# A change to a kernel

A Trainium2 kernel in Tile for eight cores. Each change is traced through the code before it is run; then its result is given, and at the end why.

## The inputs

From the reference program:

~~~python
D_MODEL = 1024
BATCH = 1
SEQ = 1024
DEPTH = 2
MLA_HEADS = 8
QK_NOPE_DIM = 128
QK_ROPE_DIM = 64
V_HEAD_DIM = 128
Q_LORA_RANK = 384
KV_LORA_RANK = 256
ROPE_THETA = 10000.0
Q_BLOCK = 128
FOURIER_GROUPS = 4
FOURIER_GROUP_DIM = 128
FOURIER_WIDTH = FOURIER_GROUPS * FOURIER_GROUP_DIM
EVEN_IN_WIDTH = Q_LORA_RANK + KV_LORA_RANK + QK_ROPE_DIM + FOURIER_WIDTH
EVEN_MIX_WIDTH = MLA_HEADS * V_HEAD_DIM + FOURIER_WIDTH
SGU_CHUNK = 128
SGU_GROUPS = 8
SGU_WIDTH = 2 * D_MODEL
SGU_GROUP_DIM = SGU_WIDTH // SGU_GROUPS
D_FF = ((8 * D_MODEL + 3 * 256 - 1) // (3 * 256)) * 256
N_EVEN = (DEPTH + 1) // 2
N_ODD = DEPTH // 2
DN_ALPHA = (2 * DEPTH) ** 0.25
DN_BETA = (8 * DEPTH) ** -0.25
LN_EPS = 1e-5
RMS_EPS = 1e-6
kernel_name = "hybrid_mla_fnet_sgu_deepnorm_encoder"
~~~

The reference program's inputs, by name, type and shape, before any split over the cores:

~~~text
x: bfloat16 [1, 1024, 1024]
even_w_in: bfloat16 [1, 1024, 1216]
even_q_norm: bfloat16 [1, 384]
even_w_uq: bfloat16 [1, 384, 1536]
even_kv_norm: bfloat16 [1, 256]
even_w_uk: bfloat16 [1, 256, 1024]
even_w_uv: bfloat16 [1, 256, 1024]
even_w_out: bfloat16 [1, 1536, 1024]
odd_w_in: bfloat16 [1, 1024, 4096]
odd_sgu_norm_g: bfloat16 [1, 2048]
odd_sgu_norm_b: bfloat16 [1, 2048]
odd_w_spatial: bfloat16 [1, 8, 128, 128]
odd_b_spatial: bfloat16 [1, 8, 128]
odd_w_out: bfloat16 [1, 2048, 1024]
mix_ln_g: bfloat16 [2, 1024]
mix_ln_b: bfloat16 [2, 1024]
ffn_w_gate: bfloat16 [2, 1024, 2816]
ffn_w_up: bfloat16 [2, 1024, 2816]
ffn_w_down: bfloat16 [2, 2816, 1024]
ffn_ln_g: bfloat16 [2, 1024]
ffn_ln_b: bfloat16 [2, 1024]
~~~

## The kernel

This version passes the check below.

~~~python
import ml_dtypes
import numpy as np
import concourse.bass as bass
import concourse.tile as tile
from concourse import mybir
from concourse.libnrt import PhysicalAddress, get_dma_mask_from_physical, logical_to_physical_core_id
from concourse.replica_groups import get_hbm_peer
BF = mybir.dt.bfloat16
F32 = mybir.dt.float32
F32R = mybir.dt.float32r
ALU = mybir.AluOpType
ACT = mybir.ActivationFunctionType
AX = mybir.AxisListType
P = 128
S = 1024
D = 1024
H = 8
ALPHA = 4.0 ** 0.25
SCALE = 192.0 ** -0.5
def input_shard_spec():
    return {
        "x": (None, ("core_a", "core_b", "hbm"), None),
        "ffn_w_gate": (None, None, "hbm"),
        "ffn_w_up": (None, None, "hbm"),
        "ffn_w_down": (None, "hbm", None),
    }
def _tables():
    inv = 1.0 / (10000.0 ** (np.arange(0, 64, 2, dtype=np.float64) / 64.0))
    ang = np.arange(S, dtype=np.float64)[:, None] * inv[None, :]
    cos, sin = np.cos(ang), np.sin(ang)
    ktab = np.concatenate([cos, sin], axis=1).astype(np.float32)
    p = np.arange(P)
    j, half = p % 32, (p // 32) % 2
    qtab = np.zeros((8, P, 2, P), np.float32)
    for c in range(8):
        t = c * P + np.arange(P)
        qtab[c, :, 0, :] = cos[t][:, j].T
        qtab[c, :, 1, :] = np.where(half == 0, -1.0, 1.0)[:, None] * sin[t][:, j].T
    t = np.arange(S)
    th = 2.0 * np.pi * ((t[:, None] * t[None, :]) % S) / S
    cs, sn = np.cos(th), np.sin(th)
    dft = np.zeros((8, P, 8, 2, P), np.float32)
    for c in range(8):
        k = slice(c * P, (c + 1) * P)
        dft[c, :, :, 0, :] = cs[:, k].reshape(8, P, P).transpose(1, 0, 2)
        dft[c, :, :, 1, :] = sn[:, k].reshape(8, P, P).transpose(1, 0, 2)
    d = np.arange(P)
    td = 2.0 * np.pi * ((d[:, None] * d[None, :]) % P) / P
    nrm = 1.0 / np.sqrt(float(S * P))
    fd = np.concatenate([np.cos(td) * nrm, -np.sin(td) * nrm], axis=1)
    bf = ml_dtypes.bfloat16
    return dict(
        ktab=ktab,
        qtab=qtab.reshape(8 * P, 2 * P),
        dft=dft.reshape(8 * P, 8 * 2 * P).astype(bf),
        fd=fd.astype(bf),
        ident=np.eye(P, dtype=np.float32),
        identb=np.eye(P, dtype=np.float32).astype(bf),
    )
ARRIVE = 16
NFT = 11
DEPTH = 3
RING = (9, 8, 10)
def kernel(tc, ins, outs):
    nc = tc.nc
    out = outs[0]
    tabs = {k: nc.inline_tensor(v, name="tab_" + k) for k, v in _tables().items()}
    sy, ac, gp, ve, pe = nc.sync, nc.scalar, nc.gpsimd, nc.vector, nc.tensor
    pid = gp.partition_id()
    NOSYNC = mybir.DependencyInfo(mybir.DependencyClass.NoSync, mybir.DependencyReason.DATA)
    SYNC = mybir.DependencyInfo(mybir.DependencyClass.Sync, mybir.DependencyReason.DATA)
    def after(ins_, to, kind=None):
        tc.add_manual_dep(ins_.ins, to.ins.name, kind or SYNC)
        return ins_
    recent = []
    def ld(gated=True, **kw):
        d = tc.keep_in_program_order(sy.dma_start(**kw))
        if gated:
            if len(recent) >= DEPTH:
                after(d, recent[-DEPTH])
            recent.append(d)
        return d
    import contextlib
    ctx = contextlib.ExitStack()
    with ctx:
        cst = ctx.enter_context(tc.tile_pool(name="cst", bufs=1))
        ring1 = ctx.enter_context(tc.tile_pool(name="ring", bufs=RING[0]))
        act = ctx.enter_context(tc.tile_pool(name="act", bufs=1))
        lnctx = ctx.enter_context(tc.tile_pool(name="ln", bufs=1))
        psm = ctx.enter_context(tc.tile_pool(name="psm", bufs=4, space=bass.MemoryType.PSUM))
        ps_ctx = contextlib.ExitStack()
        psb = ps_ctx.enter_context(tc.tile_pool(name="psb", bufs=2, space=bass.MemoryType.PSUM))
        def big(name="big"):
            return psb.tile([P, 1024], F32, name=name, tag="big")
        def mid(name="mid", dt=F32):
            return psm.tile([P, 512 if dt == F32 else 1024], dt, name=name, tag="mid")
        ev_ctx = contextlib.ExitStack()
        x_sb = cst.tile([P, D], BF, name="x_sb")
        identb = cst.tile([P, P], BF, name="identb")
        ident = cst.tile([P, P], F32, name="ident")
        xch = [[act.tile([P, 512], BF, name=f"xch{i}{hh}") for hh in range(2)] for i in range(4)]
        mixT = act.tile([P, 12, P], BF, name="mixT")
        ev = ev_ctx.enter_context(tc.tile_pool(name="ev", bufs=1, side="right"))
        pre_ctx = contextlib.ExitStack()
        pre = pre_ctx.enter_context(tc.tile_pool(name="pre", bufs=1))
        w_in = ins["even_w_in"][0].rearrange("(k p) c -> p k c", p=P)
        wi_kv = pre.tile([P, 8, 320], BF, name="wi_kv")
        wi_q = pre.tile([P, 8, 384], BF, name="wi_q")
        def slot(k):
            return ring1.tile([P, 2048], BF, name="wr", tag="wr")[:].rearrange("p (k c) -> p k c", k=k)
        w_uk, w_uv = slot(2), slot(2)
        wi_f = [slot(4) for _ in range(2)]
        w_uq = pre.tile([P, 3, 1536], BF, name="w_uq")
        ktab = pre.tile([P, 64], F32, name="ktab")
        qtab = pre.tile([P, 2, P], F32, name="qtab")
        dft = ev.tile([P, 8, 2 * P], BF, name="dft")
        kvg = pre.tile([P, 256], BF, name="kvg")
        qg = pre.tile([P, 384], BF, name="qg")
        fd = ev.tile([P, 2, P], BF, name="fd")
        warm = cst.tile([P, 512], BF, name="warm")
        ve.memset(warm[:], 0.0)
        def keep_warm(n):
            w = mid("warm")
            for _ in range(n):
                tc.keep_in_program_order(pe.matmul(w[:], warm[:, 0:P], warm[:], start=True, stop=True))
        pid_a = ac.partition_id()
        ld(gated=False, out=x_sb[:], in_=ins["x"][0])
        ac.dma_start(out=identb[:], in_=tabs["identb"][:, :])
        ld(gated=False, out=wi_q[:], in_=w_in[:, :, 0:384])
        ac.dma_start(out=ktab[:], in_=tabs["ktab"][bass.ds(pid_a * P, P), :])
        ld(gated=False, out=qg[:], in_=ins["even_q_norm"][0].partition_broadcast(P))
        ld(gated=False, out=ident[:], in_=tabs["ident"][:, :])
        ld(gated=False, out=wi_kv[:], in_=w_in[:, :, 384:704])
        ld(gated=False, out=kvg[:], in_=ins["even_kv_norm"][0].partition_broadcast(P))
        ld(gated=False, out=w_uq[:], in_=ins["even_w_uq"][0].rearrange("(k p) c -> p k c", p=P))
        ld(gated=False, out=w_uk, in_=ins["even_w_uk"][0].rearrange("(k p) c -> p k c", p=P))
        gp.dma_start(out=qtab[:].rearrange("p a b -> p (a b)"), in_=tabs["qtab"][bass.ds(pid * P, P), :])
        neghalf = cst.tile([P, 1], F32, name="neghalf")
        gp.memset(neghalf[:], -0.5)
        eps = cst.tile([P, 1], F32, name="eps")
        gp.memset(eps[:], 1e-5)
        qz = ev.tile([P, H, P], F32R, name="qz")
        gp.memset(qz[:].bitcast(F32), 0.0)
        def rsqrt(dst, src):
            gp.tensor_tensor(out=dst, in0=src, in1=neghalf[:], op=ALU.pow)
        def flat(t):
            return t.rearrange("p a b -> p (a b)")
        def transpose_to(dst3, src, n, ps_name="tp"):
            tp = mid(ps_name, BF)
            for k in range(n):
                pe.transpose(tp[:, k * P:(k + 1) * P], src[:, k * P:(k + 1) * P], identb[:])
            h = n // 2 * P
            ve.tensor_copy(out=flat(dst3)[:, :h], in_=tp[:, :h])
            ve.tensor_copy(out=flat(dst3)[:, h:n * P], in_=tp[:, h:n * P])
        xT = ev.tile([P, 8, P], BF, name="xT")
        keep_warm(6)
        transpose_to(xT[:], x_sb, 8)
        def rms_scale(ps, n, nm, extra):
            sq = pre.tile([P, n], F32, name="sq" + nm)
            ss = pre.tile([P, 1], F32, name="ss" + nm)
            ac.activation(out=sq[:], in_=ps, func=ACT.Square, accum_out=ss[:])
            e = 1.0 / (extra * extra)
            ms = pre.tile([P, 1], F32, name="ms" + nm)
            ve.tensor_scalar(out=ms[:], in0=ss[:], scalar1=e / n, scalar2=1e-6 * e, op0=ALU.mult, op1=ALU.add)
            rs = pre.tile([P, 1], F32, name="rs" + nm)
            rsqrt(rs[:], ms[:])
            return rs
        hq = mid("hq")
        for k in range(8):
            pe.matmul(hq[:, :384], xT[:, k, :], wi_q[:, k, :], start=(k == 0), stop=(k == 7))
        rs_q = rms_scale(hq[:, :384], 384, "q", SCALE)
        cq = pre.tile([P, 384], F32, name="cq")
        ve.scalar_tensor_tensor(out=cq[:], in0=hq[:, :384], scalar=rs_q[:], in1=qg[:], op0=ALU.mult, op1=ALU.mult)
        hkv = mid("hkv")
        for k in range(8):
            pe.matmul(hkv[:, :320], xT[:, k, :], wi_kv[:, k, :], start=(k == 0), stop=(k == 7))
        keep_warm(4)
        tp = mid("cqTp")
        for k in range(3):
            pe.transpose(tp[:, k * P:(k + 1) * P], cq[:, k * P:(k + 1) * P], ident[:])
        cqh = pre.tile([P, 3, P], BF, name="cqh")
        cql = pre.tile([P, 3, P], BF, name="cql")
        tpv = tp[:, :384].rearrange("p (a b) -> p a b", a=3)
        ac.copy(out=cqh[:], in_=tpv)
        ve.tensor_tensor(out=cql[:], in0=tpv, in1=cqh[:], op=ALU.subtract)
        rs_kv = rms_scale(hkv[:, :256], 256, "kv", 1.0)
        pk = ev.tile([P, 384], F32R, name="pk")
        pk_all = ev.tile([P, 8, 384], F32R, name="pk_all")
        vo = ev.tile([P, 1024], BF, name="vo")
        v_all = ev.tile([P, 8, 1024], BF, name="v_all")
        kr2 = pre.tile([P, P], F32, name="kr2")
        kt = pre.tile([P, 4, 32], F32, name="kt")
        t1, t2 = hkv[:, 256:288], hkv[:, 288:320]
        co, si = ktab[:, 0:32], ktab[:, 32:64]
        ve.tensor_tensor(out=kt[:, 0, :], in0=t1, in1=co, op=ALU.mult)
        ve.tensor_tensor(out=kt[:, 1, :], in0=t2, in1=si, op=ALU.mult)
        ve.tensor_tensor(out=kt[:, 2, :], in0=t1, in1=si, op=ALU.mult)
        ve.tensor_tensor(out=kt[:, 3, :], in0=t2, in1=co, op=ALU.mult)
        for o in (0, 64):
            ve.tensor_tensor(out=kr2[:, o:o + 32], in0=kt[:, 0, :], in1=kt[:, 1, :], op=ALU.subtract)
            ve.tensor_tensor(out=kr2[:, o + 32:o + 64], in0=kt[:, 2, :], in1=kt[:, 3, :], op=ALU.add)
        ck = pre.tile([P, 256], F32, name="ck")
        ve.scalar_tensor_tensor(out=ck[:], in0=hkv[:, :256], scalar=rs_kv[:], in1=kvg[:], op0=ALU.mult, op1=ALU.mult)
        tp = mid("ckTp")
        pe.transpose(tp[:, 2 * P:3 * P], kr2[:], ident[:])
        pe.transpose(tp[:, 0:P], ck[:, 0:P], ident[:])
        pe.transpose(tp[:, P:2 * P], ck[:, P:2 * P], ident[:])
        ve.tensor_copy(out=pk[:], in_=tp[:, :384])
        ckb = pre.tile([P, 2, P], BF, name="ckb")
        ac.copy(out=ckb[:].rearrange("p a b -> p (a b)"), in_=tp[:, :256])
        fo = ev.tile([P, 512], BF, name="fo")
        f_all = ev.tile([P, 8, 512], BF, name="f_all")
        agc = contextlib.ExitStack()
        cc = agc.enter_context(tc.collective(replica_groups=[list(range(8))], shared_outs=[pk_all[:], f_all[:], v_all[:]], sems=3))
        i1 = cc.remote_dma_broadcast_einops(pk_all[:], pk[:], remote_sem=cc.sems[0], repeat="R p f -> S p R f")
        ag1 = cc.last_trigger
        after(gp.dma_start(out=w_uv, in_=ins["even_w_uv"][0].rearrange("(k p) c -> p k c", p=P)), ag1, NOSYNC)
        cc.wait_inc(cc.sems[0], i1, acquire=[pk_all[:]])
        w_usw = pre.tile([P, 3, H, 2, 32], BF, name="w_usw")
        uq5 = w_uq[:].rearrange("p k (h c) -> p k h c", h=H)
        w_ur = pre.tile([P, 3, H, 64], BF, name="w_ur")
        for k in range(3):
            gp.tensor_copy(out=w_ur[:, k, :, :], in_=uq5[:, k, :, 128:192])
            ve.tensor_copy(out=w_usw[:, k, :, 0, :], in_=uq5[:, k, :, 160:192])
            ve.tensor_copy(out=w_usw[:, k, :, 1, :], in_=uq5[:, k, :, 128:160])
        qnh = pre.tile([P, H, P], BF, name="qnh")
        qnl = pre.tile([P, H, P], BF, name="qnl")
        for h0 in range(0, H, 4):
            qn = mid("qn")
            for h in range(4):
                n = 0
                for k in range(3):
                    for c in (cqh, cql):
                        pe.matmul(qn[:, h * P:(h + 1) * P], uq5[:, k, h0 + h, 0:128], c[:, k, :], start=(n == 0), stop=(n == 5))
                        n += 1
            qn3 = qn[:].rearrange("p (a b) -> p a b", a=4)
            ac.copy(out=qnh[:, h0:h0 + 4, :], in_=qn3)
            ve.tensor_tensor(out=qnl[:, h0:h0 + 4, :], in0=qn3, in1=qnh[:, h0:h0 + 4, :], op=ALU.subtract)
        w_ukT = pre.tile([P, H, 256], BF, name="w_ukT")
        for h0 in range(0, H, 4):
            tp = mid("ukTp", BF)
            for h in range(4):
                for l in range(2):
                    pe.transpose(tp[:, (h * 2 + l) * P:(h * 2 + l + 1) * P], w_uk[:, l, (h0 + h) * P:(h0 + h + 1) * P], identb[:])
            ve.tensor_copy(out=w_ukT[:, h0:h0 + 4, :].rearrange("p a b -> p (a b)"), in_=tp[:])
        qr = mid("qr")
        for m in range(4):
            for k in range(3):
                pe.matmul(qr[:, m * P:(m + 1) * P], w_ur[:, k, 2 * m:2 * m + 2, :].rearrange("p a b -> p (a b)"), cqh[:, k, :], start=(k == 0), stop=(k == 2))
        qs = mid("qs")
        for m in range(4):
            for k in range(3):
                pe.matmul(qs[:, m * P:(m + 1) * P], w_usw[:, k, 2 * m:2 * m + 2, :, :].rearrange("p a b c -> p (a b c)"), cqh[:, k, :], start=(k == 0), stop=(k == 2))
        qa1 = pre.tile([P, 4, P], F32, name="qa1")
        qa2 = pre.tile([P, 4, P], F32, name="qa2")
        ve.tensor_tensor(out=qa1[:], in0=qr[:].rearrange("p (a b) -> p a b", a=4), in1=qtab[:, 0:1, :].to_broadcast([P, 4, P]), op=ALU.mult)
        ve.tensor_tensor(out=qa2[:], in0=qs[:].rearrange("p (a b) -> p a b", a=4), in1=qtab[:, 1:2, :].to_broadcast([P, 4, P]), op=ALU.mult)
        qz4 = qz[:].rearrange("p (m two) b -> p m two b", two=2)
        ve.tensor_tensor(out=qz4[0:64, :, 0, :], in0=qa1[0:64], in1=qa2[0:64], op=ALU.add)
        ve.tensor_tensor(out=qz4[64:128, :, 1, :], in0=qa1[64:128], in1=qa2[64:128], op=ALU.add)
        qab = ev.tile([P, H, 2, P], F32R, name="qab")
        def q_latent(h0):
            qp = mid("qp")
            for h in range(2):
                for l in range(2):
                    o = (h * 2 + l) * P
                    m = pe.matmul(qp[:, o:o + P], w_ukT[:, h0 + h, l * P:(l + 1) * P], qnh[:, h0 + h, :], start=True, stop=False)
                    if h + l == 0:
                        link(m)
                    m = pe.matmul(qp[:, o:o + P], w_ukT[:, h0 + h, l * P:(l + 1) * P], qnl[:, h0 + h, :], start=False, stop=True)
            chain[0] = m
            ac.copy(out=qab[:, h0:h0 + 2, :, :].rearrange("p a b c -> p (a b c)"), in_=qp[:])
        agvs = []
        def v_own():
            for hh in range(2):
                vp = mid("vown")
                for l in range(2):
                    m = pe.matmul(vp[:], ckb[:, l, :], w_uv[:, l, hh * 512:(hh + 1) * 512], start=(l == 0), stop=(l == 1))
                    if hh + l == 0:
                        link(m)
                chain[0] = m
                v_copy = ac.copy(out=vo[:, hh * 512:(hh + 1) * 512], in_=vp[:])
            iv = cc.remote_dma_broadcast_einops(v_all[:], vo[:], remote_sem=cc.sems[2], repeat="R p f -> S p R f")
            agvs.extend((cc.last_trigger, v_copy))
            cc.wait_inc(cc.sems[2], iv, acquire=[v_all[:]])
        for i, edge in enumerate((ag1, ag1)):
            after(ld(out=wi_f[i], in_=w_in[:, i * 4:i * 4 + 4, 704:1216]), edge)
        rings = [ring1]
        nload = [0]
        def ring_tile():
            i = nload[0] % sum(RING)
            nload[0] += 1
            pool = rings[0 if i < RING[0] else 1 if i < RING[0] + RING[1] else 2]
            return pool.tile([P, 2048], BF, name="wr", tag="wr")
        def load_cols(w, c0, n=256):
            v = ring_tile()[:, :8 * n].rearrange("p (k c) -> p k c", k=8)
            ld(out=v, in_=w.rearrange("(k p) c -> p k c", p=P)[:, :, c0:c0 + n])
            return v
        def load_rows(w, r0, n=2, edge=None):
            v = ring_tile()[:, :n * 1024].rearrange("p (k c) -> p k c", k=n)
            d = ld(out=v, in_=w[r0:r0 + n * P, :].rearrange("(k p) c -> p k c", p=P))
            if edge is not None:
                after(d, edge)
            return v
        def load_all_rows(w, nt):
            return [load_rows(w, c * 2 * P, min(2, nt - 2 * c)) for c in range((nt + 1) // 2)]
        lns = [(nm, li) for nm in ("mix_ln_g", "mix_ln_b", "ffn_ln_g", "ffn_ln_b") for li in range(2)]
        bcs = {key: lnctx.tile([P, D], BF, name="bc_%s%d" % key) for key in lns}
        def row(dst, src, n):
            ld(gated=False, out=dst, in_=src.rearrange("(a n) -> a n", a=1))
            return dst
        def spread_rows():
            stage = row(flat(tb[0:1]), ins["odd_sgu_norm_b"][0], 2048)
            rw = cst.tile([1, D], BF, name="rw")
            seats = [bcs[key][0:1, :] for key in lns[1:]] + [rw[:]]
            for i, (seat, (nm, li)) in enumerate(zip(seats, lns)):
                row(seat, ins[nm][li], D)
                if len(wo_e) < 6:
                    wo_e.append(load_rows(ins["even_w_out"][0], len(wo_e) * 2 * P))
            def run():
              for o in range(0, 2048, 1024):
                gp.partition_broadcast(bnb[:, o:o + 1024], stage[:, o:o + 1024], channels=P)
              for key, seat in zip(lns, seats):
                gp.partition_broadcast(bcs[key][:], seat, channels=P)
            return run
        def sgu_loads():
            ld(out=wsp[:], in_=ins["odd_w_spatial"][0].rearrange("g p q -> p g q"))
            run = spread_rows()
            after(gp.memset(bsr[:], 0.0), agv, NOSYNC)
            ld(gated=False, out=flat(bsr[0:1]), in_=ins["odd_b_spatial"][0].rearrange("(a g) q -> a (g q)", a=1))
            after(gp.memset(one[:], 0.0), agv, NOSYNC)
            gp.memset(one[0:1, :], 1.0)
            return run
        def f_path(hf, half):
            for k in range(half * 4, half * 4 + 4):
                pe.matmul(hf[:], xT[:, k, :], wi_f[half][:, k % 4, :], start=(k == 0), stop=(k == 7))
            if half:
                ac.copy(out=fo[:], in_=hf[:])
                i2 = cc.remote_dma_broadcast_einops(f_all[:], fo[:], remote_sem=cc.sems[1], repeat="R p f -> S p R f")
                cc.wait_inc(cc.sems[1], i2, acquire=[f_all[:]])
                agc.close()
                after(gp.dma_start(out=flat(dft[:]), in_=tabs["dft"][bass.ds(pid * P, P), :]), ag1)
        at_ctx = contextlib.ExitStack()
        at = at_ctx.enter_context(tc.tile_pool(name="at", bufs=2, side="right", reuse_waits="tile"))
        def fourier():
            pq = at.tile([P, 4, 2 * P], BF, name="pq", bufs=1)
            for g in range(4):
                fp = mid("fp")
                for k in range(8):
                    pe.matmul(fp[:, :256], f_all[:, k, g * P:(g + 1) * P], dft[:, k, :], start=(k == 0), stop=(k == 7))
                (ve.tensor_copy if g % 2 else ac.copy)(out=pq[:, g, :], in_=fp[:, :256])
            fy = mid("fy")
            for g in range(4):
                pe.matmul(fy[:, g * P:(g + 1) * P], fd[:, 0, :], pq[:, g, 0:P], start=True, stop=False)
                pe.matmul(fy[:, g * P:(g + 1) * P], fd[:, 1, :], pq[:, g, P:2 * P], start=False, stop=True)
            ve.tensor_copy(out=mixT[:, 8:12, :], in_=fy[:].rearrange("p (a b) -> p a b", a=4))
        chain = [None]
        def link(m):
            if chain[0] is not None:
                after(m, chain[0], NOSYNC)
        prs, pTs = {}, {}
        def scores(h):
            s = big("s")
            for kh in range(2):
                o = s[:, kh * 512:(kh + 1) * 512]
                r = slice(kh * 4, kh * 4 + 4)
                m = pe.matmul(o, qab[:, h, 0, :], pk_all[:, r, 0:P], start=True, stop=False)
                if kh == 0:
                    link(m)
                pe.matmul(o, qab[:, h, 1, :], pk_all[:, r, P:2 * P], start=False, stop=False)
                m = pe.matmul(o, qz[:, h, :], pk_all[:, r, 2 * P:3 * P], start=False, stop=True)
            chain[0] = m
            nm = at.tile([P, 1], F32, name="nm", bufs=3)
            ve.tensor_reduce(out=nm[:], in_=s[:], axis=AX.X, op=ALU.max, negate=True)
            pr = at.tile([P, 1024], BF, name="pr", bufs=3)
            l = at.tile([P, 1], F32, name="l", bufs=3)
            ac.activation(out=pr[:], in_=s[:], func=ACT.Exp, bias=nm[:], scale=1.0, accum_out=l[:])
            ve.reciprocal(out=l[:], in_=l[:])
            dg = at.tile([P, P], BF, name="dg", bufs=3)
            ve.tensor_scalar(out=dg[:], in0=identb[:], scalar1=l[:], scalar2=None, op0=ALU.mult)
            prs[h] = pr, dg
        def weights_T(h):
            pr, dg = prs.pop(h)
            pT = at.tile([P, 8, P], BF, name="pT")
            for kh in range(2):
                tp = mid("pTp")
                for k in range(4):
                    kk = kh * 4 + k
                    m = pe.matmul(tp[:, k * P:(k + 1) * P], pr[:, kk * P:(kk + 1) * P], dg[:], start=True, stop=True)
                    if kk == 0:
                        link(m)
                tpv = tp[:].rearrange("p (a b) -> p a b", a=4)
                if kh == 0:
                    ve.tensor_copy(out=pT[:, 0:4, :], in_=tpv)
                else:
                    ac.copy(out=pT[:, 4:8, :], in_=tpv)
            chain[0] = m
            pTs[h] = pT
        def values(h):
            pT = pTs.pop(h)
            op = mid("op")
            for k in range(8):
                m = pe.matmul(op[:, :P], v_all[:, k, h * P:(h + 1) * P], pT[:, k, :], start=(k == 0), stop=(k == 7))
                if k == 0:
                    link(m)
            chain[0] = m
            ve.tensor_copy(out=mixT[:, h, :], in_=op[:, :P])
        q_latent(0)
        scores(0)
        v_own()
        agv = agvs[0]
        scores(1)
        for h0 in range(2, H, 2):
            q_latent(h0)
        pre_ctx.close()
        rings.append(ctx.enter_context(tc.tile_pool(name="ring2", bufs=RING[1], reuse_waits="tile")))
        sg_ = ctx.enter_context(tc.tile_pool(name="sgu", bufs=1, reuse_waits="tile"))
        wsT = sg_.tile([P, 8, P], BF, name="wsT")
        tb = sg_.tile([P, 16, P], BF, name="tb")
        wsp = sg_.tile([P, 8, P], BF, name="wsp")
        bnb = sg_.tile([P, 2048], BF, name="bnb")
        bsr = sg_.tile([P, 8, P], BF, name="bsr")
        one = sg_.tile([P, P], BF, name="one")
        recent.clear()
        wo_e = [load_rows(ins["even_w_out"][0], i * 2 * P, edge=agvs[1]) for i in range(4)]
        ld(gated=False, out=flat(fd[:]), in_=tabs["fd"][:, :])
        rows = cst.tile([104, P], BF, name="rows")
        for i, nm in enumerate(("mix_ln_g", "mix_ln_b", "ffn_ln_g", "ffn_ln_b")):
            ld(gated=False, out=rows[i * 16:(i + 1) * 16, :], in_=ins[nm].rearrange("l (k p) -> (l k) p", p=P))
        ld(gated=False, out=rows[64:80, :], in_=ins["odd_sgu_norm_g"].rearrange("l (k p) -> (l k) p", p=P))
        spread = sgu_loads()
        scores(2)
        weights_T(0)
        scores(3)
        weights_T(1)
        hf = mid("hf")
        for half in range(2):
            f_path(hf, half)
        values(0)
        for h in range(2, H):
            if h + 2 < H:
                scores(h + 2)
            weights_T(h)
            if h == 4:
                spread()
            if h == 6:
                transpose_to(wsT[:], flat(wsp[:]), 8, "wsTp")
            if h == 5:
                fourier()
            values(h - 1)
        values(H - 1)
        at_ctx.close()
        ps_ctx.close()
        psy = ctx.enter_context(tc.tile_pool(name="psy", bufs=4, space=bass.MemoryType.PSUM, reuse_waits="tile"))
        colT = cst.tile([P, 104], F32, name="colT")
        tp = mid("rowsT", BF)
        pe.transpose(tp[:, :80], rows[:80, :], identb[:80, :80])
        ve.tensor_copy(out=colT[:, :80], in_=tp[:, :80])
        SEGS = ((0, 512), (512, 256), (768, 128), (896, 128))
        def rows_matmul(lhs, ntile, ws, segs=SEGS, late=None):
            order = [t for t in range(ntile) if t != late] + ([] if late is None else [late])
            ys = [psy.tile([P, 512], F32, name="y", tag="y") for _ in segs]
            m = None
            for y, (o, n) in zip(ys, segs):
                prev = m
                for t in order:
                    m = pe.matmul(y[:, :n], lhs[:, t, :], ws[t // 2][:, t % 2, o:o + n], start=(t == order[0]), stop=(t == order[-1]))
                    if prev is not None and t == order[0]:
                        after(m, prev, NOSYNC)
            return ys
        scr = cst.tile([P, 1], F32, name="scr")
        PIECES = ((0, 256), (256, 384), (640, 384))
        def load_table(func):
            tc.keep_in_program_order(ac.activation(out=scr[:], in_=eps[:], func=func))
        def layer_norm(ys, resid, scale, gb, bb, gcol, last=False, fill=None, prep=None):
            r = lnctx.tile([P, D], F32, name="r")
            st = lnctx.tile([P, len(SEGS), 6], F32, name="st")
            for i, (o, n_) in enumerate(SEGS):
                c = slice(o, o + n_)
                if prep is not None and i == 0:
                    prep(0)
                    if last:
                        prep(1)
                elif prep is not None and i == 1 and not last:
                    after(prep(1), stat, NOSYNC)
                if scale == 1.0:
                    ve.tensor_tensor(out=r[:, c], in0=resid[:, c], in1=ys[i][:, :n_], op=ALU.add)
                else:
                    ve.scalar_tensor_tensor(out=r[:, c], in0=resid[:, c], scalar=scale, in1=ys[i][:, :n_], op0=ALU.mult, op1=ALU.add)
                stat = ve.bn_stats(out=st[:, i, :], in_=r[:, c])
            if fill is not None:
                drain = fill()
            elif not last:
                keep_warm(7)
            mv = lnctx.tile([P, 2], F32, name="mv")
            ve.bn_aggr(out=mv[:], in_=flat(st[:]))
            vv = lnctx.tile([P, 1], F32, name="vv")
            rs = lnctx.tile([P, 1], F32, name="rsl")
            if last:
                ac.activation(out=vv[:], in_=mv[:, 1:2], func=ACT.Sqrt, bias=eps[:], scale=1.0)
            else:
                ve.tensor_scalar(out=vv[:], in0=mv[:, 1:2], scalar1=1e-5, scalar2=None, op0=ALU.add)
                rsqrt(rs[:], vv[:])
            if not last:
                nmu = lnctx.tile([P, 1], F32, name="nmu")
                ve.tensor_scalar(out=nmu[:], in0=mv[:, 0:1], scalar1=-1.0, scalar2=None, op0=ALU.mult)
            if last:
                xo = [lnctx.tile([P, n], BF, name=f"xo{i}") for i, (_, n) in enumerate(PIECES)]
                done = None
                for i, (o, n) in enumerate(PIECES):
                    c = slice(o, o + n)
                    a = ve.scalar_tensor_tensor(out=r[:, c], in0=r[:, c], scalar=mv[:, 0:1], in1=gb[:, c], op0=ALU.subtract, op1=ALU.mult)
                    if i == 0:
                        ve.reciprocal(out=rs[:], in_=vv[:])
                    else:
                        after(a, done, NOSYNC)
                    done = ve.scalar_tensor_tensor(out=xo[i][:], in0=r[:, c], scalar=rs[:], in1=bb[:, c], op0=ALU.mult, op1=ALU.add)
                return None, xo
            nh = [lnctx.tile([P, 512], BF, name=f"n{hh}") for hh in range(2)]
            ac.activation(out=nh[1][:, 128:512], in_=r[:, 640:1024], func=ACT.Identity, bias=nmu[:], scale=1.0)
            for dst, src in ((nh[0][:, 0:256], r[:, 0:256]), (nh[0][:, 256:512], r[:, 256:512]), (nh[1][:, 0:128], r[:, 512:640])):
                ve.tensor_scalar(out=dst, in0=src, scalar1=mv[:, 0:1], scalar2=None, op0=ALU.subtract)
            dg = lnctx.tile([P, P], BF, name="dgl")
            ve.tensor_scalar(out=dg[:], in0=identb[:], scalar1=rs[:], scalar2=None, op0=ALU.mult)
            xt = [lnctx.tile([P, 4, P], BF, name=f"xt{hh}", bufs=2) for hh in range(2)]
            tps = [[psy.tile([P, 512], F32, name="lnT", tag="y") for hh in range(2)] for _ in range(2)]
            for k in range(4):
                for hh in range(2):
                    pe.matmul(tps[k // 2][hh][:, k % 2 * P:(k % 2 + 1) * P], nh[hh][:, k * P:(k + 1) * P], dg[:], start=True, stop=True)
            for k in range(4):
                for hh in range(2):
                    src = tps[k // 2][hh][:, k % 2 * P:(k % 2 + 1) * P]
                    j = gcol + hh * 4 + k
                    sc, bi = colT[:, j:j + 1], colT[:, 16 + j:17 + j]
                    if hh:
                        last_a = ac.activation(out=xt[hh][:, k, :], in_=src, func=ACT.Identity, bias=bi, scale=sc)
                    else:
                        edge = ve.tensor_scalar(out=xt[hh][:, k, :], in0=src, scalar1=sc, scalar2=bi, op0=ALU.mult, op1=ALU.add)
            if fill is not None:
                drain(last_a)
            ra = lnctx.tile([P, 1], F32, name="ra")
            after(ve.tensor_scalar(out=ra[:], in0=rs[:], scalar1=ALPHA, scalar2=None, op0=ALU.mult), edge, NOSYNC)
            xr = lnctx.tile([P, D], F32, name="xr")
            for hh in range(2):
                c = slice(hh * 512, (hh + 1) * 512)
                after(ve.scalar_tensor_tensor(out=r[:, c], in0=nh[hh][:], scalar=ra[:], in1=gb[:, c], op0=ALU.mult, op1=ALU.mult), edge, NOSYNC)
                ve.scalar_tensor_tensor(out=xr[:, c], in0=bb[:, c], scalar=ALPHA, in1=r[:, c], op0=ALU.mult, op1=ALU.add)
            return xt, xr
        KORD = [(hh, k) for k in range(4) for hh in range(2)]
        def mm8(o, lhs, rhs):
            for i, (hh, k) in enumerate(KORD):
                pe.matmul(o, lhs(hh, k), rhs(hh, k), start=(i == 0), stop=(i == 7))
        def to_peer(cc, pairs, sem):
            for arm in tc.SwitchCoreId([mybir.EngineType.Pool], n=128):
                peer = get_hbm_peer(arm.pa)
                for dst, src in pairs:
                    cc.remote_dma(dst, src, remote_sem=sem, pid=peer.peer_pid, routing_id=peer.peer_routing_id, dma_engine_mask=peer.peer_dma_mask)
            cc.wait_inc(sem, ARRIVE * len(pairs), acquire=[dst for dst, _ in pairs])
        def sgu_table():
            tps = []
            for c in range(4):
                tp = mid("tbp")
                for j in range(4):
                    t = c * 4 + j
                    pe.matmul(tp[:, j * P:(j + 1) * P], one[:], bsr[:, t // 2, :], start=True, stop=False)
                    pe.matmul(tp[:, j * P:(j + 1) * P], bnb[:, t * P:(t + 1) * P], wsT[:, t // 2, :], start=False, stop=True)
                if c < 2:
                    ac.copy(out=flat(tb[:, c * 4:c * 4 + 4, :]), in_=tp[:])
                tps.append(tp)
            def drain(edge):
                for c in (2, 3):
                    after(ac.copy(out=flat(tb[:, c * 4:c * 4 + 4, :]), in_=tps[c][:]), edge, NOSYNC)
            return drain
        gb, bb = bcs["mix_ln_g", 0], bcs["mix_ln_b", 0]
        y = rows_matmul(mixT, 12, wo_e, late=7)
        ev_ctx.close()
        rings.append(ctx.enter_context(tc.tile_pool(name="ring3", bufs=RING[2], side="right", reuse_waits="tile")))
        pctx = contextlib.ExitStack()
        pair = pctx.enter_context(tc.collective(replica_groups=[list(range(8))], shared_outs=[t[:] for two in xch for t in two], sems=7))
        passed = pair.remote_sem_update_broadcast(pair.sems[6]).ins
        load_table(ACT.Silu)
        x1T, x1 = layer_norm(y, x_sb, ALPHA, gb, bb, 0, fill=sgu_table)
        ffp = ctx.enter_context(tc.tile_pool(name="ffp", bufs=1, reuse_waits="tile"))
        def ffn(xt, xr, li):
            px = [t[:].rearrange("p (k t) -> p k t", k=4) for t in xch[2 * li]]
            pp = xch[2 * li + 1]
            to_peer(pair, [(xch[2 * li][hh][:], flat(xt[hh][:])) for hh in range(2)], pair.sems[3 * li])
            hT = [ffp.tile([P, NFT, P], BF, name="hT" + s) for s in ("o", "p")]
            wg, wu = {}, {}
            def load(c):
                n = min(256, NFT * P - c * 256)
                wg[c] = load_cols(ins["ffn_w_gate"][li], c * 256, n)
                wu[c] = load_cols(ins["ffn_w_up"][li], c * 256, n)
            def half(c, which):
                src = (xt, px)[which]
                nj = wg[c].shape[2] // P
                ps = [mid("gu") for _ in range(2)]
                both = list(zip(ps, (wg[c], wu[c])))
                first = c == 0 and which == 0
                if first:
                    for i, (hh, k) in enumerate(KORD):
                        for m, w in both:
                            pe.matmul(m[:, :P], w[:, hh * 4 + k, :P], src[hh][:, k, :], start=(i == 0), stop=(i == 7))
                for m, w in both:
                    for j in range(first, nj):
                        mm8(m[:, j * P:(j + 1) * P], lambda hh, k: w[:, hh * 4 + k, j * P:(j + 1) * P], lambda hh, k: src[hh][:, k, :])
                sg = ffp.tile([P, 256], F32, name="sg", bufs=2)
                ac.activation(out=sg[:, :nj * P], in_=ps[0][:, :nj * P], func=ACT.Silu)
                ve.tensor_tensor(out=flat(hT[which][:, 2 * c:2 * c + nj, :]), in0=ps[1][:, :nj * P], in1=sg[:, :nj * P], op=ALU.mult)
            for c in range(3):
                load(c)
                half(c, 0)
            for c in range(3):
                half(c, 1)
            for c in range(3, 6):
                load(c)
                half(c, 0)
                half(c, 1)
            wd = load_all_rows(ins["ffn_w_down"][li], NFT)
            gb, bb = bcs["ffn_ln_g", li], bcs["ffn_ln_b", li]
            for hh in range(2):
                (yp,) = rows_matmul(hT[1], NFT, wd, ((hh * 512, 512),))
                pc = ffp.tile([P, 512], BF, name=f"pc{hh}")
                ac.copy(out=pc[:], in_=yp[:])
                to_peer(pair, [(pp[hh][:], pc[:])], pair.sems[3 * li + 1 + hh])
            yo = rows_matmul(hT[0], NFT, wd)
            def prep(hh):
                for eng, o, n in ((ve, 0, 512),) if hh == 0 else ((gp, 768, 256), (ve, 512, 256)):
                    c = slice(o, o + n)
                    p = eng.tensor_tensor(out=xr[:, c], in0=xr[:, c], in1=pp[hh][:, o % 512:o % 512 + n], op=ALU.add)
                return p
            return yo, gb, bb, prep
        y, gb, bb, prep = ffn(x1T, x1, 0)
        load_table(ACT.Gelu)
        x2T, x2 = layer_norm(y, x1, 1.0, gb, bb, 32, prep=prep)
        od_ctx = contextlib.ExitStack()
        od = od_ctx.enter_context(tc.tile_pool(name="od", bufs=1, side="right", reuse_waits="tile"))
        wo_in = ins["odd_w_in"][0]
        v = od.tile([P, 2048], F32, name="v")
        vst = od.tile([P, 4, 6], F32, name="vst")
        for c in range(4):
            vp = mid("vp")
            for j in range(2):
                wt = load_cols(wo_in, 2048 + c * 512 + j * 256)
                mm8(vp[:, j * 256:(j + 1) * 256], lambda hh, k: x2T[hh][:, k, :], lambda hh, k: wt[:, hh * 4 + k, :])
            ac.activation(out=v[:, c * 512:(c + 1) * 512], in_=vp[:], func=ACT.Gelu)
            ve.bn_stats(out=vst[:, c, :], in_=v[:, c * 512:(c + 1) * 512])
        vmv = od.tile([P, 2], F32, name="vmv")
        ve.bn_aggr(out=vmv[:], in_=flat(vst[:]))
        vvv = lnctx.tile([P, 1], F32, name="vv")
        ve.tensor_scalar(out=vvv[:], in0=vmv[:, 1:2], scalar1=1e-5, scalar2=None, op0=ALU.add)
        vrs = lnctx.tile([P, 1], F32, name="rsl")
        rsqrt(vrs[:], vvv[:])
        vn = od.tile([P, 2048], BF, name="vn")
        for c in range(4):
            cc_ = slice(c * 512, (c + 1) * 512)
            ve.tensor_scalar(out=vn[:, cc_], in0=v[:, cc_], scalar1=vmv[:, 0:1], scalar2=vrs[:], op0=ALU.subtract, op1=ALU.mult)
        uT = od.tile([P, 16, P], BF, name="uT")
        mT = od.tile([P, 16, P], BF, name="mT")
        def spatial(c):
            for _ in range(1):
                sp = mid("sp")
                for j in range(4):
                    t = c * 4 + j
                    pe.matmul(sp[:, j * P:(j + 1) * P], vn[:, t * P:(t + 1) * P], wsT[:, t // 2, :], start=True, stop=True)
                for j in range(4):
                    t = c * 4 + j
                    ve.scalar_tensor_tensor(out=mT[:, t, :], in0=sp[:, j * P:(j + 1) * P], scalar=colT[:, 64 + t:65 + t], in1=tb[:, t, :], op0=ALU.mult, op1=ALU.add)
        for c in range(8):
            if c >= 4:
                spatial(c - 4)
            wt = load_cols(wo_in, c * 256)
            up = mid("up")
            for j in range(2):
                mm8(up[:, j * P:(j + 1) * P], lambda hh, k: wt[:, hh * 4 + k, j * P:(j + 1) * P], lambda hh, k: x2T[hh][:, k, :])
            ac.activation(out=flat(uT[:, 2 * c:2 * c + 2, :]), in_=up[:, :256], func=ACT.Gelu)
            for d in (2 * c - 8, 2 * c - 7) if c >= 4 else ():
                ve.tensor_tensor(out=mT[:, 2 * d:2 * d + 2, :], in0=mT[:, 2 * d:2 * d + 2, :], in1=uT[:, 2 * d:2 * d + 2, :], op=ALU.mult)
        wo_o = load_all_rows(ins["odd_w_out"][0], 16)
        gb, bb = bcs["mix_ln_g", 1], bcs["mix_ln_b", 1]
        y = rows_matmul(mT, 16, wo_o)
        od_ctx.close()
        every = ctx.enter_context(tc.tile_pool(name="ot", bufs=1, side="right", reuse_waits="tile"))
        land = [every.tile([P, 7, n], BF, name=f"land{i}") for i, (_, n) in enumerate(PIECES)]
        pid_s = sy.partition_id()
        load_table(ACT.Silu)
        x3T, x3 = layer_norm(y, x2, 1.0, gb, bb, 8)
        y, gb, bb, prep = ffn(x3T, x3, 1)
        load_table(ACT.Sqrt)
        pair.wait_inc(pair.sems[6], passed.remote_sem_inc(), acquire=[xch[0][0][:]])
        pctx.close()
        _, xo = layer_norm(y, x3, 1.0, gb, bb, 40, last=True, prep=prep)
        outr = out[0].rearrange("(r p) d -> p r d", p=P)
        with tc.collective(replica_groups=[list(range(8))], shared_outs=[t[:] for t in land], sems=3) as oc:
            for arm in tc.SwitchCoreId([mybir.EngineType.Pool], n=512):
                rank = arm.logical % 8
                phys = [logical_to_physical_core_id(arm.logical - rank + r, arm.node_id_4, trn_type="TRN2") for r in range(8)]
                masks = [get_dma_mask_from_physical(phys[r], phys[0]) for r in range(8)]
                if rank == 0:
                    oc.wait_entry_barrier(synchronizes=[t[:] for t in land])
                    for i, t in enumerate(land):
                        oc.wait_inc(oc.sems[i], sum(bin(masks[r]).count("1") for r in range(1, 8)), acquire=[t[:]])
                else:
                    to = PhysicalAddress.from_phys(phys[0])
                    for i, t in enumerate(land):
                        oc.remote_dma(t[:, rank - 1, :], xo[i][:], remote_sem=oc.sems[i], pid=to.pnc, routing_id=to.rid, dma_engine_mask=masks[rank])
        with tc.If(pid_s == 0):
            for i, own in ((0, True), (1, True), (0, False), (2, True), (1, False), (2, False)):
                o, n = PIECES[i]
                if own:
                    sy.dma_start(out=outr[:, 0, o:o + n], in_=xo[i][:])
                else:
                    sy.dma_start(out=outr[:, 1:8, o:o + n], in_=land[i][:])
~~~

## The check

Each version is built for the chip and then run in the instruction-level simulator with its race detector on. The run must end, and the outputs must be finite and agree with the reference within bounds. A version can fail by a data race, a semaphore race, a deadlock, NaN or inf, wrong values, a read of memory that it has not written, or a refusal by the build. The simulator fills memory that was never written with NaN and refuses most reads of bytes that still belong to an earlier tile. Tile gives a tile its slot at its first write; tiles of one tag take their slots in the order in which the code first writes them, while other ready work may be reordered; a deadlock over slots is found when the kernel is built.

## Change 1, to the kernel above

~~~diff
--- before.py
+++ after.py
@@ -29,13 +29,6 @@
     ang = np.arange(S, dtype=np.float64)[:, None] * inv[None, :]
     cos, sin = np.cos(ang), np.sin(ang)
     ktab = np.concatenate([cos, sin], axis=1).astype(np.float32)
-    p = np.arange(P)
-    j, half = p % 32, (p // 32) % 2
-    qtab = np.zeros((8, P, 2, P), np.float32)
-    for c in range(8):
-        t = c * P + np.arange(P)
-        qtab[c, :, 0, :] = cos[t][:, j].T
-        qtab[c, :, 1, :] = np.where(half == 0, -1.0, 1.0)[:, None] * sin[t][:, j].T
     t = np.arange(S)
     th = 2.0 * np.pi * ((t[:, None] * t[None, :]) % S) / S
     cs, sn = np.cos(th), np.sin(th)
@@ -51,10 +44,8 @@
     bf = ml_dtypes.bfloat16
     return dict(
         ktab=ktab,
-        qtab=qtab.reshape(8 * P, 2 * P),
         dft=dft.reshape(8 * P, 8 * 2 * P).astype(bf),
         fd=fd.astype(bf),
-        ident=np.eye(P, dtype=np.float32),
         identb=np.eye(P, dtype=np.float32).astype(bf),
     )
 ARRIVE = 16
@@ -116,6 +107,8 @@
         dft = ev.tile([P, 8, 2 * P], BF, name="dft")
         kvg = pre.tile([P, 256], BF, name="kvg")
         qg = pre.tile([P, 384], BF, name="qg")
+        grow = pre.tile([1, 640], BF, name="grow")
+        ones = pre.tile([1, P], BF, name="ones")
         fd = ev.tile([P, 2, P], BF, name="fd")
         warm = cst.tile([P, 512], BF, name="warm")
         ve.memset(warm[:], 0.0)
@@ -126,15 +119,15 @@
         pid_a = ac.partition_id()
         ld(gated=False, out=x_sb[:], in_=ins["x"][0])
         ac.dma_start(out=identb[:], in_=tabs["identb"][:, :])
+        ld(gated=False, out=grow[:, 0:384], in_=ins["even_q_norm"][0].rearrange("(a n) -> a n", a=1))
+        ld(gated=False, out=grow[:, 384:640], in_=ins["even_kv_norm"][0].rearrange("(a n) -> a n", a=1))
         ld(gated=False, out=wi_q[:], in_=w_in[:, :, 0:384])
         ac.dma_start(out=ktab[:], in_=tabs["ktab"][bass.ds(pid_a * P, P), :])
-        ld(gated=False, out=qg[:], in_=ins["even_q_norm"][0].partition_broadcast(P))
-        ld(gated=False, out=ident[:], in_=tabs["ident"][:, :])
         ld(gated=False, out=wi_kv[:], in_=w_in[:, :, 384:704])
-        ld(gated=False, out=kvg[:], in_=ins["even_kv_norm"][0].partition_broadcast(P))
         ld(gated=False, out=w_uq[:], in_=ins["even_w_uq"][0].rearrange("(k p) c -> p k c", p=P))
         ld(gated=False, out=w_uk, in_=ins["even_w_uk"][0].rearrange("(k p) c -> p k c", p=P))
-        gp.dma_start(out=qtab[:].rearrange("p a b -> p (a b)"), in_=tabs["qtab"][bass.ds(pid * P, P), :])
+        ve.memset(ones[:], 1.0)
+        ac.copy(out=ident[:], in_=identb[:])
         neghalf = cst.tile([P, 1], F32, name="neghalf")
         gp.memset(neghalf[:], -0.5)
         eps = cst.tile([P, 1], F32, name="eps")
@@ -165,6 +158,19 @@
             rs = pre.tile([P, 1], F32, name="rs" + nm)
             rsqrt(rs[:], ms[:])
             return rs
+        qtt = pre.tile([P, 2, 4, 32], F32, name="qtt")
+        for i in range(4):
+            ve.tensor_copy(out=qtt[:, 0, i, :], in_=ktab[:, 0:32])
+            ve.tensor_scalar(out=qtt[:, 1, i, :], in0=ktab[:, 32:64], scalar1=1.0 if i % 2 else -1.0, scalar2=None, op0=ALU.mult)
+        tt = big("qtT")
+        for i in range(2):
+            pe.transpose(tt[:, i * P:(i + 1) * P], qtt[:, i, :, :].rearrange("p a b -> p (a b)"), ident[:])
+        ac.copy(out=qtab[:].rearrange("p a b -> p (a b)"), in_=tt[:, :2 * P])
+        gains = big("gains")
+        pe.matmul(gains[:, 0:384], ones[:], grow[:, 0:384], start=True, stop=True)
+        pe.matmul(gains[:, 512:768], ones[:], grow[:, 384:640], start=True, stop=True)
+        ac.copy(out=qg[:], in_=gains[:, 0:384])
+        ac.copy(out=kvg[:], in_=gains[:, 512:768])
         hq = mid("hq")
         for k in range(8):
             pe.matmul(hq[:, :384], xT[:, k, :], wi_q[:, k, :], start=(k == 0), stop=(k == 7))
@@ -174,10 +180,10 @@
         hkv = mid("hkv")
         for k in range(8):
             pe.matmul(hkv[:, :320], xT[:, k, :], wi_kv[:, k, :], start=(k == 0), stop=(k == 7))
-        keep_warm(4)
         tp = mid("cqTp")
         for k in range(3):
             pe.transpose(tp[:, k * P:(k + 1) * P], cq[:, k * P:(k + 1) * P], ident[:])
+        keep_warm(4)
         cqh = pre.tile([P, 3, P], BF, name="cqh")
         cql = pre.tile([P, 3, P], BF, name="cql")
         tpv = tp[:, :384].rearrange("p (a b) -> p a b", a=3)
~~~

### Trace

1. The hunks, in order:
   - `_tables` loses `qtab` and `ident`.
   - `pre` gains `grow` [1,640] BF and `ones` [1,128] BF.
   - Two `sy` loads fill `grow`. The loads of `qg`, `ident`, `kvg` and `qtab` go.
   - `ve.memset(ones)` and `ac.copy(ident, identb)` are added.
   - `qtt` [P,2,4,32] F32 is added in `pre`. Two tiles of PSUM tag "big" (`qtT`, `gains`) are added, with two transposes, two matmuls and three ACT copies.
   - `keep_warm(4)` moves behind the `cqTp` transposes.

2. Does `_tables` still have its names? `p`, `j` and `half` served only `qtab`. `t` is set again by `t = np.arange(S)`, and `cos` and `sin` still feed `ktab`. `tabs["qtab"]` and `tabs["ident"]` have no remaining reader. `pid` is still used for `dft`. Closed.

3. Is the rebuilt `qtab` equal to the old one?
   - `ktab` row t of this core holds cos in 0:32 and sin in 32:64.
   - For i=0, `qtt[:,0,0,:]` is cos and `qtt[:,1,0,:]` is -sin. For i=1 the factor is +1, and i=3 is the last, also +1.
   - After flattening, column i*32+j becomes partition p after the transpose, so j = p%32 and the sign is -1 where (p//32)%2 is 0.
   - That is the removed formula. The second transpose goes to columns 128:256, which is `qtab[:,1,:]`. Values agree.

4. Is `ident` written before it is read? `ac.copy(out=ident[:], in_=identb[:])` stands ahead of the `qtT` transposes in the code, and 0 and 1 are exact in bf16. The fp32 transposes take fp32 data, fp32 identity and fp32 PSUM output, the form `cqTp` already has. Tile orders the copy after the `identb` DMA.

5. Are the gain matmuls legal?
   - The contraction is 1: `ones` [1,128] is stationary, `grow[:,0:384]` is moving, giving [128,384].
   - A "big" tile is 4096 B, two banks: columns 0:384 fall in the first bank and 512:768 in the second. Each matmul is `start=True, stop=True` and within 512 columns.
   - Each output is 1.0 times a bf16 value, so the copy into BF `qg` or `kvg` is exact.
   - `grow` gets 0:384 and 384:640 from two loads, covering every byte the matmuls read. The gains were loaded into BF tiles on `sy` before, so no cast appears.
   - The copies read only written columns.

6. Can slots of tag "big" or "mid" lock up?
   - "big" has two slots: `qtT` slot 0, `gains` slot 1, `s` of `scores(0)` slot 0, `s` of `scores(1)` slot 1. Slot 0 needs the `qtab` copy and slot 1 the two gain copies; neither depends on a score.
   - "mid" has four: warm 0, xT `tp` 1, `hq` 2, `hkv` 3, `cqTp` 0, warm 1, `ckTp` 2. `cqTp` needs `cq`, hence `qg`, hence `gains`, none of which needs the later warm tile. Slot 1 is free after the copies to `xT`, and slot 2 after `rms_scale` and `cq`.
   - PSUM is 4 + 2*2 = 8 banks, unchanged.

7. Do removed DMAs take a needed wait away? The dropped loads were ungated (`gated=False`) or on `gp`, so `recent` is unchanged. Each former reader of `qg`, `kvg`, `ident` and `qtab` now depends on an ACT write that Tile tracks. No manual edge names a removed instruction. No race found.

8. Does SBUF still fit? `pre` grows by 1280 + 256 + 1024 = 2560 B per partition (even a one-partition tile takes its bytes on all partitions). The total matters while `pre` and `at` are both open: `at` is entered before `pre_ctx.close()`, and `scores(0)` and `scores(1)` run in between. Bytes, with [P,1] tiles rounded to 32:
   - cst: 2048+256+512+1024+32+32+2048+256+416+32 = 6656.
   - ring: 9*4096 = 36864. act: 8*1024+3072 = 11264.
   - ln: eight `bcs` 16384, `r` and `xr` 8192, `st` 96, `xo` 2048, `n` 2048, `dgl` 256, `xt` 4096, five small 160: 33280.
   - ev: `dft` 4096, `fd` 512, `qz` 4096, `xT` 2048, `pk` 1536, `pk_all` 12288, `vo` 2048, `v_all` 16384, `fo` 1024, `f_all` 8192, `qab` 8192: 60416.
   - at: `pq` 2048, `nm` and `l` 192, `pr` 6144, `dg` 768, `pT` 4096: 13248.

9. `pre` before the change:
   - `wi_kv` 5120, `wi_q` 6144, `w_uq` 9216, `ktab` 256, `qtab` 1024, `kvg` 512, `qg` 768: 23040.
   - `sq` tiles 2560, six small 192, `cq` 1536, `cqh` and `cql` 1536, `kr2` 512, `kt` 512, `ck` 1024, `ckb` 512: 8384, making 31424.
   - `w_usw` and `w_ur` 6144, `qnh` and `qnl` 4096, `w_ukT` 4096, `qa1` and `qa2` 4096: 18432, making 49856.
   - After the change it is 52416.

10. Sum before: 6656+36864+11264+33280+49856+60416+13248 = 211584. The Trainium skill's SBUF page gives 224 KiB active less a 16 KiB descriptor scratch, about 208 KiB = 212992 B. The passing code has 1408 B left.
    - After: 211584 + 2560 = 214144, over by 1152 B.
    - Does rounding decide it? Without rounding, the roughly twenty small slots save under 600 B, so it stays over.
    - Do the removed loads free anything? `qtab`, `qg`, `kvg` and `ident` all keep their tiles.

11. Could the later phase show a looser limit? After `pre` closes, ring2 (32768) and `sgu` (14592) make 47360, below the old `pre`. A ninth slot in ring2 would make 51456, and with the rest 213184, just past 212992; the ring sizes look fitted to that limit. What remains open is whether the pools reserve their whole size at once: `ln` and parts of `cst` are written only later. They lie below `pre` on the left side and outlive it, so a stack layout must reserve them. The allocator's code is not printed.

12. Weighing. Arithmetic, ordering, slots and operands all close. The one open fault is space: 2560 B of new tiles in a pool that had about 1408 B to spare. It would be met at build, on every schedule. The expectation is that the build refuses the kernel for lack of SBUF, with a fair reserve because the limit is stated only approximately and the allocator is unseen.

Verdict before the run: the build refuses it (chance of passing: 36 in 100).

### Result

The version was refused by the build.

~~~text
ValueError: Not enough space for pool "at" with 12.9375 kb per partition, max_allocated=0 in MemoryType.SB. There was 11.65625 kb per partition left
Pool allocated at kernel.py:410
~~~

## Trying a fix

Step 10 found this overflow. The message gives `at` 12.9375 kb, its 13248 B, with 11.65625 kb (11936 B) left: 1312 B short. `grow` and `qtt` must stop adding 2304 B to `pre`; they die before `qa2` and `qa1` start, so they can share those slots.

~~~diff
--- before.py
+++ after.py
@@ -108,5 +108,5 @@
         kvg = pre.tile([P, 256], BF, name="kvg")
         qg = pre.tile([P, 384], BF, name="qg")
-        grow = pre.tile([1, 640], BF, name="grow")
+        grow = pre.tile([P, 640], BF, name="grow", tag="qa2")[0:1, :]
         ones = pre.tile([1, P], BF, name="ones")
         fd = ev.tile([P, 2, P], BF, name="fd")
@@ -159,5 +159,5 @@
             rsqrt(rs[:], ms[:])
             return rs
-        qtt = pre.tile([P, 2, 4, 32], F32, name="qtt")
+        qtt = pre.tile([P, 2, 4, 32], F32, name="qtt", tag="qa1")
         for i in range(4):
             ve.tensor_copy(out=qtt[:, 0, i, :], in_=ktab[:, 0:32])
@@ -258,6 +258,6 @@
             for k in range(3):
                 pe.matmul(qs[:, m * P:(m + 1) * P], w_usw[:, k, 2 * m:2 * m + 2, :, :].rearrange("p a b c -> p (a b c)"), cqh[:, k, :], start=(k == 0), stop=(k == 2))
-        qa1 = pre.tile([P, 4, P], F32, name="qa1")
-        qa2 = pre.tile([P, 4, P], F32, name="qa2")
+        qa1 = pre.tile([P, 4, P], F32, name="qa1", tag="qa1")
+        qa2 = pre.tile([P, 4, P], F32, name="qa2", tag="qa2")
         ve.tensor_tensor(out=qa1[:], in0=qr[:].rearrange("p (a b) -> p a b", a=4), in1=qtab[:, 0:1, :].to_broadcast([P, 4, P]), op=ALU.mult)
         ve.tensor_tensor(out=qa2[:], in0=qs[:].rearrange("p (a b) -> p a b", a=4), in1=qtab[:, 1:2, :].to_broadcast([P, 4, P]), op=ALU.mult)
~~~

Each shared slot keeps the 2048 B of `qa1` or `qa2`, so 14240 B should be left for the 13248 B of `at`, 992 B to spare. The shared slots make `qa1` wait for the `qtt` transposes and `qa2` for the gain matmuls; neither needs anything later, so no cycle arises. The remaining risk is a fault in the rest of the change, which the refusal hid; the trace's operand and slot steps make that unlikely. Chance of passing: 88 in 100.

The patched version passed the check.

The run confirms that freeing 2304 B lets the kernel build and pass; the patched version was not run on a chip. It cures the space fault. "`grow` and `qtt` must stop adding" is too strong: `grow` with `ones` (1536 B) would also cover 1312 B. No part of the change is given up; `qa2` gains a wait for the second gain matmul, while `qa1` already depended on the transposes through `qtab`.

## Why change 1 failed

The rule comes from the message: a pool must find its whole size free beside the pools still open. `at` opens before `pre_ctx.close()`. Before the change the gains, `ident` and `qtab` were loaded straight into their own tiles, so `pre` held no staging for them, and 1248 B stayed spare. Building them on chip kept those tiles and added the staging.

On a chip. The build refuses this version, so no program exists and nothing reaches a chip.

The trace in hindsight. The forecast was right. Steps 8 to 10 decided it, and the 13248 B of step 8 for `at` was exact. Step 10 is false in two figures: "The passing code has 1408 B left" should be 1248 B (11936+2560−13248), and "over by 1152 B" should be 1312 B. Step 12 repeats the first of them in "about 1408 B to spare"; its conclusion stands. The tiles do sum to 211584 B, so the space behaved as 160 B less than the 212992 B taken; the print does not show where those go. The result settles the doubt in step 11, which rested on the unprinted allocator: the room left when `at` was opened fits pools that had reserved their whole sizes. The patched version passed, so no second fault was hidden behind the refusal in this check.

To carry over. When a change replaces loads by on-chip construction, add the bytes, times `bufs`, of each new tile that does not share an existing slot, counting one-partition tiles at full row size, and the growth of any slot that a larger new tile shares, to the pools open together at the tightest point. Removing a load frees nothing while its destination tile stays.
